# Input-projection weight split moved to an accumulating DMA, with mask constants built on 32 partitions and copied to the rest

A Trainium2 kernel in Tile, reviewed for correctness before it was run.

## The reference

~~~python
import jax, jax.numpy as jnp
from jax import lax
import numpy as np
D_MODEL = 1024
BATCH = 1
SEQ = 512
DEPTH = 1
DEC_BATCH = 8
DEC_SEQ = 4
PAST_LEN = 4096
PAGE_SIZE = 128
A_WIDTH = D_MODEL // 2
A_HEAD_K = 128
A_HEADS = A_WIDTH // A_HEAD_K
A_HEAD_V = A_WIDTH // A_HEADS
A_CHUNK = 64
B_WIDTH = D_MODEL // 2
B_HEAD = 64
B_HEADS = B_WIDTH // B_HEAD
DECAY_LORA = 64
AAA_LORA = 64
GATE_LORA = 128
D_FF = 4 * D_MODEL
NORM_EPS = 1e-6
HGRN_NORM_EPS = 1e-5
GN_EPS = 64e-5
DECAY_SCALE = 0.6065306597126334
A_COLS = 4 * A_WIDTH
B_COLS = 3 * B_WIDTH + DECAY_LORA + AAA_LORA + GATE_LORA
GATE_COLS = 2 * D_MODEL
IN_COLS = A_COLS + B_COLS + GATE_COLS
kernel_name = "hgrn2_rwkv7_gated_hybrid_step"
def _rmsnorm(x, g, eps=NORM_EPS):
    xf = x.astype(jnp.float32)
    var = jnp.mean(jnp.square(xf), axis=-1, keepdims=True)
    return (xf * lax.rsqrt(var + eps) * g.astype(jnp.float32)).astype(x.dtype)
def _chunk_len(T):
    for c in (A_CHUNK, 32, 16, 8, 4, 2, 1):
        if T % c == 0:
            return c
    return 1
def _gla_chunked(q, k, v, logf, s0):
    B, T, H, dk = q.shape
    dv = v.shape[-1]
    C = _chunk_len(T)
    n = T // C
    def to_chunks(a):
        return a.reshape(B, n, C, H, a.shape[-1]).transpose(1, 0, 3, 2, 4)
    mask = jnp.tril(jnp.ones((C, C), dtype=bool))[:, :, None]
    def step(S, xs):
        qc, kc, vc, gc = xs
        b = jnp.cumsum(gc, axis=2)
        inter = jnp.einsum('bhtk,bhkv->bhtv', qc * jnp.exp(b), S)
        diff = b[:, :, :, None, :] - b[:, :, None, :, :]
        decay = jnp.exp(jnp.where(mask, diff, -jnp.inf))
        att = jnp.einsum('bhtk,bhtsk,bhsk->bhts', qc, decay, kc)
        intra = jnp.einsum('bhts,bhsv->bhtv', att, vc)
        b_last = b[:, :, -1:, :]
        S_new = S * jnp.exp(b_last[:, :, 0, :, None]) + jnp.einsum(
            'bhsk,bhsv->bhkv', kc * jnp.exp(b_last - b), vc)
        return S_new, inter + intra
    S, o = lax.scan(step, s0, (to_chunks(q), to_chunks(k), to_chunks(v), to_chunks(logf)))
    o = o.transpose(1, 0, 3, 2, 4).reshape(B, T, H, dv)
    return o, S
def _hgrn2_branch(u_a, lb, hgrn_norm_w, s0):
    B, T, _ = u_a.shape
    uf = u_a.astype(jnp.float32)
    q, fz, i, g = jnp.split(uf, 4, axis=-1)
    lbh = lb.reshape(A_HEADS, A_HEAD_K)
    fz = fz.reshape(B, T, A_HEADS, A_HEAD_K)
    logf = jnp.log(lbh + (1.0 - lbh) * jax.nn.sigmoid(fz))
    k = (1.0 - lbh) * jax.nn.sigmoid(-fz)
    q = jax.nn.silu(q).reshape(B, T, A_HEADS, A_HEAD_K)
    i = i.reshape(B, T, A_HEADS, A_HEAD_V)
    o, S = _gla_chunked(q, k, i, logf, s0.astype(jnp.float32))
    o = o * lax.rsqrt(jnp.mean(jnp.square(o), axis=-1, keepdims=True) + HGRN_NORM_EPS)
    o = o * hgrn_norm_w.astype(jnp.float32).reshape(A_HEADS, A_HEAD_V)
    o = o.reshape(B, T, A_WIDTH) * jax.nn.silu(g)
    return o, S
def _rwkv7_branch(u_b, u_b_prev, s0, mu_shift, w_decay0, w_decay_up, a0, w_aaa_up,
                  w_gate_up, k_k, k_a, r_k, ln_x_w, ln_x_b):
    B, T, _ = u_b.shape
    f32 = jnp.float32
    ub = u_b.astype(f32)
    up = jnp.concatenate([u_b_prev.astype(f32)[:, None, :], ub[:, :-1]], axis=1)
    xm = ub + (up - ub) * mu_shift.astype(f32)
    s1, s2, s3 = B_WIDTH, 2 * B_WIDTH, 3 * B_WIDTH
    s4, s5 = s3 + DECAY_LORA, s3 + DECAY_LORA + AAA_LORA
    r, k, v = xm[..., :s1], xm[..., s1:s2], xm[..., s2:s3]
    wd, ad, gd = xm[..., s3:s4], xm[..., s4:s5], xm[..., s5:]
    logw = -DECAY_SCALE * jax.nn.sigmoid(w_decay0.astype(f32) + jnp.tanh(wd) @ w_decay_up.astype(f32))
    a = jax.nn.sigmoid(a0.astype(f32) + ad @ w_aaa_up.astype(f32))
    g = jax.nn.sigmoid(gd) @ w_gate_up.astype(f32)
    hs = (B, T, B_HEADS, B_HEAD)
    kk = (k * k_k.astype(f32)).reshape(hs)
    kk = kk / jnp.maximum(jnp.sqrt(jnp.sum(jnp.square(kk), axis=-1, keepdims=True)), 1e-12)
    k = k * (1.0 + (a - 1.0) * k_a.astype(f32))
    r, k, v, w, a = (t.reshape(hs) for t in (r, k, v, jnp.exp(logw), a))
    def step(S, xs):
        rt, wt, kt, vt, kkt, at = xs
        sk = jnp.einsum('bhij,bhj->bhi', S, kkt)
        S = S * wt[:, :, None, :] - sk[..., None] * (kkt * at)[:, :, None, :] + vt[..., None] * kt[:, :, None, :]
        return S, jnp.einsum('bhij,bhj->bhi', S, rt)
    tr = lambda t: jnp.swapaxes(t, 0, 1)
    S, y = lax.scan(step, s0.astype(f32), (tr(r), tr(w), tr(k), tr(v), tr(kk), tr(a)))
    y = tr(y)
    mean = jnp.mean(y, axis=-1, keepdims=True)
    var = jnp.mean(jnp.square(y - mean), axis=-1, keepdims=True)
    yn = (y - mean) * lax.rsqrt(var + GN_EPS)
    yn = yn * ln_x_w.astype(f32).reshape(B_HEADS, B_HEAD) + ln_x_b.astype(f32).reshape(B_HEADS, B_HEAD)
    bonus = jnp.sum(r * k * r_k.astype(f32), axis=-1, keepdims=True) * v
    o = (yn + bonus).reshape(B, T, B_WIDTH) * g
    return o, S
def _layer(x, h_prev, s_a, s_b, lb, norm_mix_g, w_in, mu_shift, w_decay0, w_decay_up, a0,
           w_aaa_up, w_gate_up, k_k, k_a, r_k, ln_x_w, ln_x_b, hgrn_norm_w, w_a_out, w_b_out,
           w_out, norm_mlp_g, w_up, w_down):
    h = _rmsnorm(x, norm_mix_g)
    u = jnp.einsum('btd,dc->btc', h, w_in)
    u_a = u[..., :A_COLS]
    u_b = u[..., A_COLS:A_COLS + B_COLS]
    u_g = u[..., A_COLS + B_COLS:]
    u_b_prev = h_prev @ w_in[:, A_COLS:A_COLS + B_COLS]
    o_a, s_a_new = _hgrn2_branch(u_a, lb, hgrn_norm_w, s_a)
    o_b, s_b_new = _rwkv7_branch(u_b, u_b_prev, s_b, mu_shift, w_decay0, w_decay_up, a0,
                                 w_aaa_up, w_gate_up, k_k, k_a, r_k, ln_x_w, ln_x_b)
    y_a = o_a.astype(x.dtype) @ w_a_out
    y_b = o_b.astype(x.dtype) @ w_b_out
    gate_a = jax.nn.sigmoid(u_g[..., :D_MODEL])
    gate_b = jax.nn.sigmoid(u_g[..., D_MODEL:])
    x = x + (gate_a * y_a + gate_b * y_b) @ w_out
    h2 = _rmsnorm(x, norm_mlp_g)
    x = x + jnp.square(jax.nn.relu(h2 @ w_up)) @ w_down
    return x, h[:, -1, :], s_a_new, s_b_new
def _trunk(x, shift0, sa0, sb0, norm_mix_g, w_in, mu_shift, w_decay0, w_decay_up, a0, w_aaa_up,
           w_gate_up, k_k, k_a, r_k, ln_x_w, ln_x_b, lb_logits, hgrn_norm_w, w_a_out, w_b_out,
           w_out, norm_mlp_g, w_up, w_down, norm_final_g, state_dtype):
    lb_all = jnp.cumsum(jax.nn.softmax(lb_logits.astype(jnp.float32), axis=0), axis=0)
    shifts, sas, sbs = [], [], []
    for l in range(DEPTH):
        x, sh, sa, sb = _layer(
            x, shift0[l], sa0[l], sb0[l], lb_all[l], norm_mix_g[l], w_in[l], mu_shift[l],
            w_decay0[l], w_decay_up[l], a0[l], w_aaa_up[l], w_gate_up[l], k_k[l], k_a[l], r_k[l],
            ln_x_w[l], ln_x_b[l], hgrn_norm_w[l], w_a_out[l], w_b_out[l], w_out[l],
            norm_mlp_g[l], w_up[l], w_down[l])
        shifts.append(sh)
        sas.append(sa.astype(state_dtype))
        sbs.append(sb.astype(state_dtype))
    y = _rmsnorm(x, norm_final_g)
    return y, jnp.stack(sas, axis=0), jnp.stack(sbs, axis=0), jnp.stack(shifts, axis=0)
def setup_inputs(seed: int = 0) -> dict:
    key = jax.random.key(seed)
    ks = jax.random.split(key, 32)
    f32 = jnp.float32
    nrm = lambda k, shape, s: jax.random.normal(k, shape, f32) * s
    L = DEPTH
    return {
        "x_prompt": nrm(ks[0], (BATCH, SEQ, D_MODEL), 1.0),
        "x_sample": nrm(ks[1], (DEC_BATCH, DEC_SEQ, D_MODEL), 1.0),
        "state_hgrn": nrm(ks[2], (L, DEC_BATCH, A_HEADS, A_HEAD_K, A_HEAD_V), 0.3),
        "state_wkv": nrm(ks[3], (L, DEC_BATCH, B_HEADS, B_HEAD, B_HEAD), 0.3),
        "state_shift": nrm(ks[4], (L, DEC_BATCH, D_MODEL), 1.0),
        "norm_mix_g": 1.0 + nrm(ks[5], (L, D_MODEL), 0.02),
        "w_in": nrm(ks[6], (L, D_MODEL, IN_COLS), D_MODEL ** -0.5),
        "mu_shift": jax.random.uniform(ks[7], (L, B_COLS), f32),
        "w_decay0": nrm(ks[8], (L, B_WIDTH), 0.5),
        "w_decay_up": nrm(ks[9], (L, DECAY_LORA, B_WIDTH), DECAY_LORA ** -0.5),
        "a0": nrm(ks[10], (L, B_WIDTH), 0.3),
        "w_aaa_up": nrm(ks[11], (L, AAA_LORA, B_WIDTH), AAA_LORA ** -0.5),
        "w_gate_up": nrm(ks[12], (L, GATE_LORA, B_WIDTH), GATE_LORA ** -0.5),
        "k_k": 0.85 + nrm(ks[13], (L, B_WIDTH), 0.05),
        "k_a": 1.0 + nrm(ks[14], (L, B_WIDTH), 0.05),
        "r_k": nrm(ks[15], (L, B_HEADS, B_HEAD), 0.1),
        "ln_x_w": 1.0 + nrm(ks[16], (L, B_WIDTH), 0.02),
        "ln_x_b": nrm(ks[17], (L, B_WIDTH), 0.02),
        "lb_logits": nrm(ks[18], (L + 1, A_WIDTH), 0.5),
        "hgrn_norm_w": 1.0 + nrm(ks[19], (L, A_WIDTH), 0.02),
        "w_a_out": nrm(ks[20], (L, A_WIDTH, D_MODEL), A_WIDTH ** -0.5),
        "w_b_out": nrm(ks[21], (L, B_WIDTH, D_MODEL), B_WIDTH ** -0.5),
        "w_out": nrm(ks[22], (L, D_MODEL, D_MODEL), D_MODEL ** -0.5),
        "norm_mlp_g": 1.0 + nrm(ks[23], (L, D_MODEL), 0.02),
        "w_up": nrm(ks[24], (L, D_MODEL, D_FF), D_MODEL ** -0.5),
        "w_down": nrm(ks[25], (L, D_FF, D_MODEL), D_FF ** -0.5),
        "norm_final_g": 1.0 + nrm(ks[26], (D_MODEL,), 0.02),
    }
def reference(x_prompt, x_sample, state_hgrn, state_wkv, state_shift, norm_mix_g, w_in, mu_shift,
              w_decay0, w_decay_up, a0, w_aaa_up, w_gate_up, k_k, k_a, r_k, ln_x_w, ln_x_b,
              lb_logits, hgrn_norm_w, w_a_out, w_b_out, w_out, norm_mlp_g, w_up, w_down,
              norm_final_g):
    weights = (norm_mix_g, w_in, mu_shift, w_decay0, w_decay_up, a0, w_aaa_up, w_gate_up, k_k,
               k_a, r_k, ln_x_w, ln_x_b, lb_logits, hgrn_norm_w, w_a_out, w_b_out, w_out,
               norm_mlp_g, w_up, w_down, norm_final_g)
    sdt = state_hgrn.dtype
    bp = x_prompt.shape[0]
    shift0 = jnp.zeros((DEPTH, bp, D_MODEL), x_prompt.dtype)
    sa0 = jnp.zeros((DEPTH, bp, A_HEADS, A_HEAD_K, A_HEAD_V), jnp.float32)
    sb0 = jnp.zeros((DEPTH, bp, B_HEADS, B_HEAD, B_HEAD), jnp.float32)
    y_prompt, hgrn_p, wkv_p, shift_p = _trunk(x_prompt, shift0, sa0, sb0, *weights, sdt)
    y_sample, hgrn_s, wkv_s, shift_s = _trunk(x_sample, state_shift, state_hgrn, state_wkv,
                                              *weights, sdt)
    return (y_prompt, y_sample, hgrn_p, wkv_p, shift_p, hgrn_s, wkv_s, shift_s)
_first_inputs = setup_inputs
def setup_inputs(seed=0):
    import zlib
    import numpy as np
    out = dict(_first_inputs(seed))
    spreads = {}
    factors = {'k_k': 4.453,
     'ln_x_w': 8.0,
     'ln_x_b': 8.0,
     'hgrn_norm_w': 8.0,
     'norm_mlp_g': 3.387,
     'norm_final_g': 2.792}
    for name, (base, spread) in spreads.items():
        noise = np.random.default_rng([zlib.crc32(name.encode()), seed]).standard_normal(out[name].shape)
        drawn = base * np.exp(spread * noise) if base else spread * noise
        out[name] = __import__('jax').numpy.asarray(drawn.astype(out[name].dtype))
    for name, factor in factors.items():
        out[name] = (out[name] * factor).astype(out[name].dtype)
    return out
_narrow_inputs = setup_inputs
def setup_inputs(seed=0):
    out = dict(_narrow_inputs(seed))
    wider = {'k_k': 5.01, 'ln_x_w': 4.25, 'ln_x_b': 4.15, 'hgrn_norm_w': 4.07, 'norm_final_g': 3.15}
    for name, times in wider.items():
        mean = out[name].mean()
        out[name] = (mean + times * (out[name] - mean)).astype(out[name].dtype)
    return out
_drawn_inputs = setup_inputs
def setup_inputs(seed=0):
    import zlib
    import numpy as np
    out = dict(_drawn_inputs(seed))
    spreads = {}
    factors = {}
    for name, (base, spread) in spreads.items():
        noise = np.random.default_rng([zlib.crc32(name.encode()), seed]).standard_normal(out[name].shape)
        drawn = base * np.exp(spread * noise) if base else spread * noise
        out[name] = __import__('jax').numpy.asarray(drawn.astype(out[name].dtype))
    for name, factor in factors.items():
        out[name] = (out[name] * factor).astype(out[name].dtype)
    return out
~~~

## The kernel before

This version passed the check below.

Parts that the change does not touch are left out, as marked.

~~~python
from contextlib import ExitStack
import concourse.bass as bass
import concourse.tile as tile
from concourse import mybir
from concourse._compat import with_exitstack
from concourse.masks import make_identity
F32 = mybir.dt.float32
F32R = mybir.dt.float32r
BF16 = mybir.dt.bfloat16
I32 = mybir.dt.int32
AF = mybir.ActivationFunctionType
ALU = mybir.AluOpType
AX = mybir.AxisListType
D = 1024
SEQ = 512
NB = 8
NT = 4
NSMP = NB * NT
TOK = SEQ + NSMP
COLS = TOK + NB
HALF = TOK // 2
BHALF = COLS // 2
BCUT = 256
A0 = 0
B0 = 2048
G0 = 3840
DSC = 0.6065306597126334
NORM_EPS = 1e-6
HGRN_EPS = 1e-5
GN_EPS = 64e-5
NS_X = 28
NS_Y = 12
NS_O = 12
NS_M = 43
NST = 3
NKEEP = 2
TORD = (1, 0, 3, 2, 4)
STARTUP = "s0 t01 n01 s1 t11 s2 t00 t10 n00 s3 t41 t21 t40 w n10 n11 t20 s4 n21 t30 n20 t31 n30 n40 n41 n31"
WPOS = 1
SQV = (1, 0, 0, 1, 1)
LOP = (1, 1, 1, 1, 1, 0, 1, 1, 1, 0)
PQ, LQ, ZQ, TQ = 0, 0, 1, 0
POOL_LO = 1
QUANT, FINE = 12, 4
NEED = "l0 k0 k1 r0 v0 r1 v1 l1 f0 q0 i0 g0 f1 q1 i1 g1 f2 q2 i2 g2 k2 k3 r2 r3 v2 v3 f3 q3 i3 g3"
FILL = "G8 G10 G2 G1 G3 G7 G13 G4 G11 G15 G9 G12 G5 G6 G14 G0"
X_WORK = "rw0 rw1"
Y_WORK = "hg0 hg1 hg2 hg3 rs hs"
WAIT, SOFT = object(), object()
class Clock:
    def __init__(self):
        self.ready, self.used, self.by, self.tags, self.busy = {}, {}, {}, {}, {}
        self.pe, self.gemm, self.lane, self.late = 0.0, True, None, []
    def start(self):
        self.__init__()
    def place(self, eng, t, cost):
        b = self.busy.setdefault(eng, [])
        k = len(b)
        while k and b[k - 1][1] > t:
            k -= 1
        while k < len(b) and b[k][0] < t + cost:
            t = max(t, b[k][1])
            k += 1
        b.insert(k, (t, t + cost))
# ... lines 65 to 77 left out
    def note(self, eng, cost, outs, ins, lane):
# ... lines 79 to 88 left out
        if eng == "PE":
            if r > self.pe + 0.2:
                self.late.append((self.pe, r - self.pe, outs[0].name))
            self.pe = end = max(self.pe, r) + cost
            end += 0.15
# ... lines 94 to 156 left out
def hybrid_step(ctx: ExitStack, tc: tile.TileContext, i, o):
    nc = tc.nc
    clock = Clock()
    V, A, P, T = (Timed(e, n, clock) for e, n in ((nc.vector, "V"), (nc.scalar, "A"), (nc.gpsimd, "P"), (nc.tensor, "PE")))
    SY = Timed(nc.sync, "S", clock)
    DQ = A
    QS = SY, A, P
    uid = [0]
    def nm(s):
        uid[0] += 1
        return f"{s}{uid[0]}"
    const = ctx.enter_context(tc.tile_pool(name="const", bufs=1))
    small = ctx.enter_context(tc.tile_pool(name="small", bufs=2))
    pipe = ctx.enter_context(tc.tile_pool(name="pipe", bufs=3))
    dram = ctx.enter_context(tc.tile_pool(name="dram", bufs=1, space=bass.MemoryType.DRAM))
    psd = ctx.enter_context(tc.tile_pool(name="psd", bufs=3, space=bass.MemoryType.PSUM))
    pystack, pxstack = ExitStack(), ExitStack()
    psy = pystack.enter_context(tc.tile_pool(name="psy", bufs=2, space=bass.MemoryType.PSUM))
    pse = pxstack.enter_context(tc.tile_pool(name="pse", bufs=1, space=bass.MemoryType.PSUM))
    psr = pxstack.enter_context(tc.tile_pool(name="psr", bufs=1, space=bass.MemoryType.PSUM))
    op = ctx.enter_context(tc.tile_pool(name="op", bufs=NS_O))
    yp_ = ctx.enter_context(tc.tile_pool(name="yp", bufs=NS_Y))
    hstack = ExitStack()
    hp = hstack.enter_context(tc.tile_pool(name="hp", bufs=1))
    krp = hstack.enter_context(tc.tile_pool(name="krp", bufs=2))
    xp_ = hstack.enter_context(tc.tile_pool(name="xp", bufs=NS_X))
    def S(n, dt=F32, name="s"):
        return xp_.tile([128, 552], dt, tag="x", name=nm(name))[:, 0:n]
    def Y(n, dt=F32, name="y"):
        return yp_.tile([128, 552], dt, tag="y", name=nm(name))[:, 0:n]
    def O(n, dt=F32, name="o"):
        return op.tile([128, 552], dt, tag="o", name=nm(name))[:, 0:n]
    def ph(name="ph"):
        return psd.tile([128, 512], F32, tag="d", name=nm(name))
    def pe(name="pe"):
        return pse.tile([128, 2, 512], F32, tag="e", name=nm(name))
    def pr(name="pr"):
        return psr.tile([128, 512], F32, tag="r", name=nm(name))
    def py(name="py"):
        return psy.tile([128, 512], F32, tag="y", name=nm(name))
# ... lines 197 to 208 left out
    LX, LZ = Lane(S, two_x, one_x), Lane(S, two_x, one_x)
    LY = Lane(Y, lambda name: [py(name), py(name)], py)
    def mm(out, lhsT, rhs, start=True, stop=True):
        T.matmul(out, lhsT, rhs, start=start, stop=stop)
    def act(out, in_, func=AF.Copy, **kw):
        A.activation(out=out, in_=in_, func=func, **kw)
    def tt(out, a, b, op, eng=None):
# ... lines 216 to 220 left out
    def rsq(x, scale=None, eps=None):
        n, m = x.shape
        y, t = (small.tile([128, 16], F32, tag=f"rs{e}", name=nm("rs"))[0:n, 0:m] for e in range(2))
        if scale is not None:
            tsc(x, x, scale, ALU.mult, eps, ALU.add)
        tsc(y.bitcast(I32), x.bitcast(I32), 1, ALU.arith_shift_right)
        tsc(y.bitcast(I32), y.bitcast(I32), -1.0, ALU.mult, 1597463007.0, ALU.add)
        for it in range(3):
            tt(t, y, y, ALU.mult)
            stt(t, t, -0.5, x, ALU.mult, ALU.mult)
            stt(x if it == 2 else y, t, 1.5, y, ALU.add, ALU.mult)
    ident = const.tile([128, 128], F32, name="ident")
    make_identity(nc, ident)
    eps_n = const.tile([128, 1], F32, name="eps_n")
    P.memset(eps_n, NORM_EPS)
    class W:
        pass
    def split(st):
        w = W()
        w.hi = pipe.tile([128, 1024], F32R, tag="whi", name=nm("whi"))
        w.lo = pipe.tile([128, 1024], F32R, tag="wlo", name=nm("wlo"), bufs=3)
        act(w.hi, st)
        tt(w.lo, st, w.hi.bitcast(F32), ALU.subtract)
        return w
    def load8(src, c):
        st = pipe.tile([128, 1024], F32, tag="stage", name=nm("st"), bufs=NST)
        SY.dma_start(out=st.rearrange("p (k c) -> p k c", k=8),
                          in_=src[:, c:c + 128].rearrange("(k p) c -> p k c", p=128))
        return st
    warm = small.tile([128, 1], F32, tag="warm", name="warm", bufs=1)
    act(warm, eps_n, AF.Sqrt)
    xin = {}
    gm_r = Y(128, name="gm_r")[0:8]
    gmix = const.tile([128, 8], F32, name="gmix")
    for t in TORD:
        if t == TORD[WPOS]:
            pre = load8(i["w_in"][0], B0 + 128 * 12)
        xt = (S, O)[t % 2]
        xt = [xt(512, name="xin") for _ in range(2)]
        for e in range(2):
            if t < 4:
                SY.dma_start(out=xt[e], in_=i["x_prompt"][0, 128 * t:128 * t + 128, 512 * e:512 * e + 512])
            else:
                SY.dma_start(out=xt[e][0:32, :],
                                  in_=i["x_sample"].rearrange("b t d -> (b t) d")[:, 512 * e:512 * e + 512])
                A.dma_start(out=xt[e][32:40, :], in_=i["state_shift"][0, :, 512 * e:512 * e + 512])
# ... lines 267 to 272 left out
    h_hi = hp.tile([128, 8, COLS], F32R, name="h_hi")
    h_lo = hp.tile([128, 8, COLS], F32R, name="h_lo")
    xt_d = dram.tile([128, 8, TOK], F32, name="xt_d")
    ssx = small.tile([128, 16], F32, tag="ssx", name="ssx", bufs=1)
    sh = {}
    def stats(t):
        n = 128 if t < 4 else NSMP + NB
        xt = xin[t]
        s_ = ssx[0:n, 2 * t:2 * t + 1]
# ... lines 282 to 288 left out
        tt(s_, s_, ssx[0:n, 2 * t + 1:2 * t + 2], ALU.add)
        act(s_, s_, AF.Sqrt, scale=1.0 / D, bias=eps_n[0:n])
        V.reciprocal(out=s_, in_=s_)
        pb = py("pv_pb")
# ... lines 293 to 295 left out
    def transposed(t, e):
        n = 128 if t < 4 else NSMP + NB
        m = 128 if t < 4 else NSMP
        px = ph("pv_px").rearrange("p (k c) -> p k c", c=128)
# ... lines 300 to 304 left out
    def normed(t, e):
        n = 128 if t < 4 else NSMP + NB
        m = 128 if t < 4 else NSMP
        c0 = 128 * t
# ... lines 309 to 316 left out
        tt(h_lo[:, k4, c0:c0 + n], hf[:, :, 0:n], h_hi[:, k4, c0:c0 + n].bitcast(F32), ALU.subtract,
           P if LOP[2 * t + e] else V)
    for u in STARTUP.split():
        if u == "w":
            pre = split(pre)
        elif u[0] == "s":
            stats(TORD[int(u[1])])
        else:
            {"t": transposed, "n": normed}[u[0]](TORD[int(u[1])], int(u[2]))
    class Late:
        def __getattr__(self, name):
            def call(*a, **kw):
                return tc.keep_in_program_order(getattr(nc.gpsimd, name)(*a, **kw))
            return call
    late = Late()
    ones = const.tile([128, 128], F32, name="ones")
    I2 = const.tile([128, 64], F32, name="I2")
    msk = const.tile([128, 2, 64], F32, name="msk")
    lmk = const.tile([128, 6, 32], F32, name="lmk")
    smk = const.tile([128, 64], F32, name="smk")
    bmk = const.tile([128, NB], F32, name="bmk")
    hm = const.tile([128, 2], F32, name="hm")
    mneg = const.tile([128, 1], F32, name="mneg")
    def consts1():
        late.memset(ones, 1.0)
        tt(I2, ident[:, 0:64], ident[:, 64:128], ALU.add, late)
        late.memset(hm, 0.0)
        for h in range(4):
            late.memset(hm[32 * h:32 * h + 32, h % 2:h % 2 + 1], 1.0)
        late.memset(msk, 1.0)
        late.memset(msk[64:128, 0, :], -1.0)
        for c in range(2):
            for m in range(2):
                late.affine_select(out=msk[64 * c:64 * c + 64, m, :], in_=msk[64 * c:64 * c + 64, m, :],
                                pattern=[[1, 64]], compare_op=ALU.is_ge if m else ALU.is_gt,
                                fill=0.0, base=0, channel_multiplier=-1)
    def consts2():
        late.memset(lmk, 1.0)
        for l, h in enumerate((16, 8, 4, 2, 1)):
            nb = 32 // (2 * h)
            for b in range(4):
                v = lmk[32 * b:32 * b + 32, l, :].rearrange("p (n w) -> p n w", n=nb)
                late.memset(v[:, :, 0:h], 0.0)
                late.affine_select(out=v, in_=v, pattern=[[-2 * h, nb], [0, 2 * h]], compare_op=ALU.is_ge,
                                fill=0.0, base=0, channel_multiplier=1)
                late.affine_select(out=v, in_=v, pattern=[[2 * h, nb], [0, 2 * h]], compare_op=ALU.is_gt,
                                fill=0.0, base=h, channel_multiplier=-1)
        for b in range(4):
            v = lmk[32 * b:32 * b + 32, 5, :]
            late.affine_select(out=v, in_=v, pattern=[[1, 32]], compare_op=ALU.is_equal, fill=0.0, base=0,
                            channel_multiplier=-1)
    def consts3():
        late.memset(smk, 1.0)
        for b in range(4):
            for n in range(2):
                v = smk[32 * b:32 * b + 32, 32 * n:32 * n + 32]
                late.affine_select(out=v, in_=v, pattern=[[1, 32]], compare_op=ALU.is_ge if n else ALU.is_gt, fill=0.0,
                                base=0, channel_multiplier=-1)
                v = v.rearrange("p (n w) -> p n w", w=NT)
                late.affine_select(out=v, in_=v, pattern=[[-NT, NB], [0, NT]], compare_op=ALU.is_ge, fill=0.0, base=0,
                                channel_multiplier=1)
        late.memset(bmk, 1.0)
        for b in range(4):
            v = bmk[32 * b:32 * b + 32]
            late.affine_select(out=v, in_=v, pattern=[[-NT, NB]], compare_op=ALU.is_ge, fill=0.0, base=0,
                            channel_multiplier=1)
            late.affine_select(out=v, in_=v, pattern=[[NT, NB]], compare_op=ALU.is_gt, fill=0.0, base=NT,
                            channel_multiplier=-1)
        late.memset(mneg, 0.0)
        for h in range(2):
            late.memset(mneg[64 * h:64 * h + 32], -1.0)
    rst64 = const.tile([128, SEQ], BF16, name="rst64")
    V.memset(rst64, 1.0)
    V.memset(rst64.rearrange("p (n w) -> p n w", w=64)[:, :, 0:1], 0.0)
    rst128 = const.tile([128, SEQ], BF16, name="rst128")
    V.memset(rst128, 1.0)
    V.memset(rst128.rearrange("p (n w) -> p n w", w=128)[:, :, 0:1], 0.0)
    rst4 = const.tile([128, 128], BF16, name="rst4")
    V.memset(rst4, 1.0)
    V.memset(rst4.rearrange("p (n w) -> p n w", w=4)[:, :, 0:1], 0.0)
    rows = [("mu_shift", 14), ("w_decay0", 4), ("a0", 4), ("k_k", 4), ("k_a", 4), ("r_k", 4), ("ln_x_w", 4),
            ("ln_x_b", 4), ("hgrn_norm_w", 4), ("lb_logits", 8), ("norm_mlp_g", 8)]
    nrow = sum(n for _, n in rows)
    prm_r = S(128, name="prm_r")[0:nrow]
    prm = const.tile([128, nrow], F32, name="prm")
    pofs = {}
    r0 = 0
    for name, n in rows:
        src = i[name]
# ... lines 406 to 420 left out
    def load4(src, c):
        st = pipe.tile([128, 1024], F32, tag="stage", name=nm("st"), bufs=NST)
        SY.dma_start(out=st.rearrange("p (k c) -> p k c", k=4),
                          in_=src[:, c:c + 256].rearrange("(k p) c -> p k c", p=128))
        return st
    def gemm(ps, w_hi, w_lo, x_hi, x_lo, n, first=True, last=True, late=0):
        K = len(w_hi)
        seq = [(w_hi, x_hi), (w_lo, x_hi), (w_hi, x_lo)]
        order = [(s, k) for s in range(3) for k in range(K - late)]
        order += [(s, k) for k in range(K - late, K) for s in range(3)]
        for s, k in order:
            w, x = seq[s]
# ... lines 433 to 435 left out
    def gemm_h(w_hi, w_lo, x_hi, x_lo, cuts, name):
        K = len(w_hi)
# ... lines 438 to 446 left out
        return res
    def column(tok):
        n = int(tok[1:])
        if tok[0] in "lrkv":
            return B0 + 128 * ({"r": 0, "k": 4, "v": 8, "l": 12}[tok[0]] + n)
        return G0 + 128 * n if tok[0] == "G" else A0 + 512 * "qfig".index(tok[0]) + 128 * n
    need, fill, done, held, plan = NEED.split(), FILL.split(), set(), [0], []
    loaded, weights = {}, {column("l0"): pre}
    def choose():
        if need and (held[0] + (1, 2)[need[0][0] == "f"] + 3 <= NS_O or not fill):
            if need[0][0] != "l":
                held[0] += (1, 2)[need[0][0] == "f"]
            return need.pop(0)
        return fill.pop(0) if fill else None
    def plan_to(n):
        while len(plan) < n and (need or fill):
            plan.append(choose())
    def ahead(c):
        for n, tok in enumerate(plan[0:3]):
            if tok not in loaded:
                loaded[tok] = load8(i["w_in"][0], column(tok))
        for tok in plan[0:2]:
            if tok in loaded and column(tok) not in weights:
                weights[column(tok)] = split(loaded[tok])
        return weights.pop(c)
    def in_unit(c, cuts=(0, HALF, TOK)):
        w = ahead(c)
        wh = [w.hi[:, 128 * k:128 * k + 128] for k in range(8)]
        wl = [w.lo[:, 128 * k:128 * k + 128] for k in range(8)]
        return gemm_h(wh, wl, [h_hi[:, k] for k in range(8)], [h_lo[:, k] for k in range(8)], cuts, "in_unit_ps")
    def b_unit(jt):
        c = BCUT if jt >= 12 else BHALF
        ps = in_unit(B0 + 128 * jt, (0, c, COLS))
        U = O(552, name="U")
        act(U[:, 0:c], ps[0])
        act(U[:, c:COLS], ps[1])
        d = O(TOK, name="d")
        us, ds = (t_[:, SEQ:TOK].rearrange("p (b t) -> p b t", b=NB) for t_ in (U, d))
        tt(d[:, 1:SEQ], U[:, 0:SEQ - 1], U[:, 1:SEQ], ALU.subtract)
        P.tensor_scalar(out=d[:, 0:1], in0=U[:, 0:1], scalar1=-1.0, scalar2=0.0, op0=ALU.mult, op1=ALU.add)
        tt(ds[:, :, 1:NT], us[:, :, 0:NT - 1], us[:, :, 1:NT], ALU.subtract, P)
        tt(ds[:, :, 0], U[:, TOK:COLS], us[:, :, 0], ALU.subtract, P)
        xm = O(TOK, name="xm")
        stt(xm, d, pv("mu_shift", jt), U[:, 0:TOK], ALU.mult, ALU.add)
        return xm
# ... lines 492 to 521 left out
    def lora_in(kind):
        x = b_unit(12 + kind)
        if kind:
            act(x, x, AF.Tanh, scale=0.5)
            tsc(x, x, 0.5, ALU.mult, 0.5, ALU.add, eng=P)
            act(gd_h, x)
# ... lines 528 to 540 left out
    pcs = small.tile([128, 4, 8], F32, tag="pcs", name="pcs", bufs=1)
    bones = const.tile([128, 128], F32R, name="bones")
# ... lines 543 to 547 left out
    zb_d = [dram.tile([4, 16, 32, 32], F32, name=f"zb_d{g}") for g in range(2)]
    xz_d = [dram.tile([4, 16, 32, 32], F32, name=f"xz_d{g}") for g in range(2)]
    gb_d = dram.tile([128, 4, TOK], F32, name="gb_d")
# ... lines 551 to 555 left out
    gs = const.tile([128, 8, 4, NSMP], F32, name="gs")
    sa_d = dram.tile([128, 2, 2, TOK], F32, name="sa_d")
    def decay_and_a(p, sig, al):
        for e, (x, b) in enumerate(((sig, "w_decay0"), (al, "a0"))):
            act(h2(x), lora(e, p), AF.Tanh, scale=0.5, bias=pv(b, p))
            tsc(x, x, 0.5, ALU.mult, 0.5, ALU.add, eng=P)
    sig, al = {}, {}
# ... lines 563 to 584 left out
    def halves(x):
        hi, lo = S(TOK, F32R, "sxh"), S(TOK, F32R, "sxl")
        act(hi, x)
        tt(lo, x, hi.bitcast(F32), ALU.subtract, P if POOL_LO else V)
        return hi, lo
    def head_sums(hi, lo):
        ps = pe("head_sums_ps")[:, :, 0:HALF]
        for k, y in enumerate((hi, lo)):
            for j in range(2):
                mm(ps[:, j], bones, y[:, j * HALF:(j + 1) * HALF], k == 0, k == 1)
        return ps
    def rw_batch(pairs, xk, xr, xv):
# ... lines 597 to 600 left out
        for p in pairs:
            sq = S(TOK, name="sq")
            act(sq, xk[p], AF.Square, scale=pv("k_k", p))
            sqp[p] = halves(sq)
        yield
# ... lines 606 to 625 left out
        for q, p in enumerate(pairs):
# ... lines 627 to 635 left out
            b8 = b.rearrange("p (n w) -> p n w", w=64)
            act(pw[:, :, 1:65], b8, AF.Exp, scale=-DSC)
            act(b, b, AF.Exp, scale=DSC)
            P.tensor_copy(out=pcs[:, p, :], in_=pw[:, :, 64])
            yield SOFT
# ... lines 641 to 654 left out
            KR[p] = krp.tile([128, 2, 8, 64], F32, tag="kr", name=nm("kr"))
# ... lines 656 to 733 left out
    def rw_inverse(g):
        bn = small.tile([128, 416], F32, tag="bn", name=nm("bn"), bufs=1)
        x = small.tile([128, 416], F32, tag="xi", name=nm("xi"), bufs=1)
# ... lines 737 to 790 left out
        D = Dg[g] = S(512, name="D16").rearrange("p (b t) -> p b t", b=16)
# ... lines 792 to 794 left out
    def rw_solve(pairs):
        XT, YT = S(512, name="XT"), S(512, name="YT")
        XT, YT = (t.rearrange("p (q b t) -> p q b t", q=2, b=8) for t in (XT, YT))
        for q, p in enumerate(pairs):
            D = Dg[p // 2][:, 8 * q:8 * q + 8, :]
# ... lines 800 to 802 left out
            for hf in range(2):
                act(TTp[p][:, :, 32 * hf:32 * hf + 32], D, AF.Copy, scale=hm[:, hf:hf + 1])
        yield
        py = LX.one("rw_solve_py").rearrange("p (q b t) -> p q b t", q=2, b=8)
# ... lines 807 to 824 left out
    GQ = {}
    def rw_affine(g):
        todo = [(2 * g + e, e, j) for e in range(2) for j in range(2)]
        before = None
        for step in todo + [None]:
# ... lines 830 to 838 left out
            if step:
# ... lines 840 to 845 left out
                W = S(512, name="W1").rearrange("p (h n w) -> p h n w", h=2, n=4)
                act(W[64:128], pw[64:128, :, :, 0:64])
                for i2 in range(2):
                    act(VU[g, 2 * j + i2][64:128, :, e].rearrange("p n h w -> p h n w"),
                        pw[64:128, :, 2 * i2:2 * i2 + 2, 64:128], AF.Copy, scale=-1.0)
                before = p, e, j, W
            yield
    def rw_chain(g):
        pairs = (2 * g, 2 * g + 1)
        hs = (slice(0, 64), slice(64, 128))
        ST = [S(512, name="st").rearrange("p (n e w) -> p n e w", n=4, e=2) for _ in range(2)]
# ... lines 857 to 867 left out
        for n in range(1, 8):
# ... lines 869 to 872 left out
            for e, p in enumerate(pairs):
                st = ST[n // 4][:, n % 4, e, :]
                stt(st, ps[:, e, :], pcs[:, p, n:n + 1], st, ALU.mult, ALU.add)
            yield
        py_ = [t.rearrange("p (n w) -> p n w", w=64) for t in LX.two("rw_chain_py")]
# ... lines 878 to 899 left out
    def gn(y, ng, S):
        s1 = small.tile([128, 8], F32, tag="gs1", name=nm("gs1"))[:, 0:ng]
# ... lines 902 to 906 left out
        s2 = small.tile([128, 8], F32, tag="gs2", name=nm("gs2"))[:, 0:ng]
# ... lines 908 to 910 left out
    ob_d = dram.tile([128, 4, TOK], F32, name="ob_d")
    def rw_out(p):
# ... lines 913 to 917 left out
        og = S(SEQ, name="og")
        act(og, pt, AF.Identity, scale=pv("ln_x_w", p), bias=pv("ln_x_b", p))
        tt(og, og, bv[p][:, 0:SEQ], ALU.add)
        tt(og, og, gB[:, 0:SEQ], ALU.mult)
# ... lines 922 to 924 left out
    def rw_state(L, p):
# ... lines 926 to 932 left out
        for q in range(4):
            T.transpose(ps[:, q, :], sn[:, q].rearrange("p h k -> p (h k)"), ident)
        s0T[p] = L.S(512, name="s0T").rearrange("p (b v) -> p b v", b=NB)
        act(s0T[p].rearrange("p b v -> p (b v)"), ps.rearrange("p q c -> p (q c)"))
        yield
    def rw_sample(L):
# ... lines 939 to 947 left out
        tt(bm, bs, sig.rearrange("p q c -> p (q c)"), ALU.subtract)
        act(pS, bs, AF.Exp, scale=-DSC)
        act(bm, bm, AF.Exp, scale=-DSC)
        act(bs, bs, AF.Exp, scale=DSC)
        tt(kr[:, :, 0], kkn, q4(bm), ALU.mult)
        tt(kr[:, :, 1], xr_, q4(pS), ALU.mult)
        tt(be[:, :, 0], kka, q4(bs), ALU.mult)
        tt(be[:, :, 1], kp, q4(bs), ALU.mult)
        pc = pS.rearrange("p (q b t) -> p q b t", q=4, t=NT)[:, :, :, NT - 1]
        bd = L.S(512, name="bd").rearrange("p (q m c) -> p q m c", q=4, m=4)
        for m in range(4):
            tt(bd[:, :, m].rearrange("p q (b t) -> p q b t", t=NT),
               be[:, :, m % 2].rearrange("p q (b t) -> p q b t", t=NT), bc(pc, 3, NT), ALU.mult)
        vx = L.S(512, name="vx").rearrange("p (q m c) -> p q m c", q=4, m=4)
        P.memset(vx, 0.0)
# ... lines 963 to 966 left out
        for p in range(4):
            for h in range(2):
                mm(ps[64 * h:64 * h + 64, p, :], be[64 * h:64 * h + 64, p].rearrange("p m c -> p (m c)"),
                   kr[64 * h:64 * h + 64, p].rearrange("p m c -> p (m c)"))
        tt(ms, ps, bc(smk, 1, 4), ALU.mult)
        for src, dst in ((bd, bt), (vx, uv)):
            if src is vx:
# ... lines 974 to 982 left out
        for p in range(4):
            for q in (p, p + 1) if p % 2 == 0 else ():
                kms[q] = km = L.S(544, name="km")
                P.memset(km, 0.0)
                P.tensor_copy(out=km.rearrange("p (b w) -> p b w", w=68)[:, :, 0:64]
                              .rearrange("p b (m t) -> p b m t", m=2)[:, :, :, 0:NT],
                              in_=kr[:, q].rearrange("p m (b t) -> p b m t", t=NT))
            if p % 2 == 0:
                yield
            km = kms[p]
            for b in range(NB):
                for h in range(2):
                    mm(pz[64 * h:64 * h + 64, p, :], km[64 * h:64 * h + 64, 64 * b:64 * b + 64],
# ... lines 996 to 1025 left out
        for p in range(4):
            act(og[:, p, :], pt[:, p, :], AF.Identity, scale=pv("ln_x_w", p), bias=pv("ln_x_b", p))
        tt(gs[:, 6], bvs, og, ALU.add)
        done.add("rs")
        def masked(p):
            um = L.S(512, name="um").rearrange("p (b w) -> p b w", b=NB)
            tt(um, bc(u[:, p, :], 1, NB), bc(bmk, 2, 64), ALU.mult)
            return um
        um = masked(0)
        yield
        for p in range(5):
            if p < 4:
                pn = L.one("rw_sample_pn").rearrange("p (b w) -> p b w", b=NB)
                for h in range(2):
                    mm(pn[64 * h:64 * h + 64], bt[64 * h:64 * h + 64, p, :], um[64 * h:64 * h + 64])
# ... lines 1041 to 1083 left out
    gt_d = dram.tile([16, 128, TOK], F32, name="gt_d")
    def gate_unit(j):
        ps = in_unit(G0 + 128 * j)
        g = O(TOK, name="gt")
        for j_ in range(2):
            act(g[:, j_ * HALF:(j_ + 1) * HALF], ps[j_], AF.Tanh, scale=0.5)
        SY.dma_start(out=gt_d[j], in_=g)
    lbt = small.tile([128, 4, 4], F32, tag="lbt", name="lbt", bufs=1)
# ... lines 1092 to 1103 left out
    ga = const.tile([128, 5, 4, NSMP], F32, name="ga")
    ss_h = const.tile([128, 4, 4], F32, name="ss_h")
    xq, xk2, xb, xvv, xg = {}, {}, {}, {}, {}
    oa_d = dram.tile([128, 4, TOK], F32, name="oa_d")
    def a_unit(kind, h):
        ps = in_unit(A0 + 512 * kind + 128 * h)
        hv = lambda t: [(t[:, 0:HALF], ps[0]), (t[:, HALF:TOK], ps[1])]
        if kind in (0, 3):
            x = O(TOK, name="xq")
            (xq if kind == 0 else xg)[h] = x
            for t, p_ in hv(x):
                act(t, p_, AF.Tanh, scale=0.5)
                stt(t, t, 1.0, p_, ALU.add, ALU.mult)
            P.tensor_copy(out=ga[:, 4 if kind else 0, h, :], in_=x[:, SEQ:TOK])
        elif kind == 1:
# ... lines 1119 to 1122 left out
            act(xb[h], xk2[h], AF.Sigmoid)
            act(xk2[h], xk2[h], AF.Sigmoid, scale=-1.0)
            tsc(xk2[h], xk2[h], omlb[:, h:h + 1], ALU.mult)
            act(xb[h], xb[h], AF.Ln, scale=omlb[:, h:h + 1], bias=lb[:, h:h + 1])
            P.tensor_copy(out=ga[:, 1, h, :], in_=xb[h][:, SEQ:TOK])
            P.tensor_copy(out=ga[:, 2, h, :], in_=xk2[h][:, SEQ:TOK])
# ... lines 1129 to 1142 left out
    def hg_head(L, h):
# ... lines 1144 to 1151 left out
        def level(hw):
            E = L.S(SEQ, name="E")
# ... lines 1154 to 1171 left out
        for e in range(2):
            tt(sm[e], pl[e].rearrange("p (c l t) -> p c l t", c=2, l=6), bc(lmk, 1, 2), ALU.mult)
        for hw in (32, 64):
            level(hw)
# ... lines 1176 to 1186 left out
        for hw, po_ in ((64, p64), (32, p32)):
            X = lev[hw]
# ... lines 1189 to 1203 left out
        el = small.tile([128, 4], F32, tag="el", name=nm("el"))
# ... lines 1205 to 1215 left out
        for c in range(4):
            mm(pk[:, c, :], kt[:, c, :], vt[:, c, :])
        st = L.S(512, name="hst").rearrange("p (c t) -> p c t", c=4)
        act(st[:, 0, :], pk[:, 0, :])
        for c in range(1, 4):
            stt(st[:, c, :], st[:, c - 1, :], el[:, c:c + 1], pk[:, c, :], ALU.mult, ALU.add)
        DQ.dma_start(out=o["hg_p"][0, 0, h], in_=st[:, 3, :])
        yield
        po = L.one("hg_head_po").rearrange("p (c t) -> p c t", c=4)
        for c in range(4):
            mm(po[:, c, :], at[:, c, :], vt[:, c, :], True, c == 0)
            if c:
                mm(po[:, c, :], qh[:, 128 * c:128 * c + 128], st[:, c - 1, :], False, True)
        y = L.S(512, name="hy").rearrange("p (c t) -> p c t", c=4)
        act(y, po, AF.Copy, scale=0.5)
        jk = L.S(512, name="jk").rearrange("p (c t) -> p c t", c=4)
        for c in range(4):
# ... lines 1233 to 1244 left out
    def hg_sample(L):
# ... lines 1246 to 1254 left out
        V.tensor_tensor_scan(b, rst4, lf, 0.0, ALU.mult, ALU.add)
        b4 = b.rearrange("p (n t) -> p n t", t=NT)
        X1 = L.S(128, name="X1")
        decayed(X, q, k, b, E, 2)
        decayed(X1, q, k, b, E, 1)
        act(qh, b, AF.Exp)
        tt(kh.rearrange("p (n t) -> p n t", t=NT), b4[:, :, NT - 1:NT].to_broadcast([128, 32, NT]), b4, ALU.subtract)
        act(kh, kh, AF.Exp)
        P.tensor_copy(out=el, in_=qh.rearrange("p (n t) -> p n t", t=NT)[:, :, NT - 1])
        tt(qh, qh, q, ALU.mult)
        tt(kh, kh, k, ALU.mult)
# ... lines 1266 to 1272 left out
        T.transpose(pv_[:, 0:128], v, ident)
        tt(sm, pl, lmk[:, 3:6, :], ALU.mult)
        V.tensor_reduce(out=at, in_=sm.rearrange("p l t -> p t l"), axis=AX.X, op=ALU.add)
        act(tv, pv_[:, 0:128])
        tk, vs, x3s = [], [], []
        for src, lo in ((kh, 1), (v, 2)):
            x3 = L.S(384, F32R, name="x3").rearrange("p (h m t) -> p h m t", h=4, m=3)
            s4 = src.rearrange("p (h t) -> p h t", h=4)
            for m in range(3):
                if m != lo:
                    act(x3[:, :, m], s4)
            tt(x3[:, :, lo], s4, x3[:, :, 0].bitcast(F32), ALU.subtract)
            x3s.append(x3)
        yield
# ... lines 1287 to 1297 left out
        for h in range(4):
            if h % 2 == 0:
                P.memset(qm[h // 2], 0.0)
            P.tensor_copy(out=qm[h // 2][:, 256 * (h % 2):256 * (h % 2) + 288].rearrange("p (b w) -> p b w", w=36)[:, :, 0:NT],
                          in_=qh[:, 32 * h:32 * h + 32].rearrange("p (b t) -> p b t", t=NT))
        for e in range(2):
            ss_ = [L.S(512, name="s0A").rearrange("p (b v) -> p b v", b=4) for _ in range(4)]
# ... lines 1305 to 1307 left out
            for b_ in range(4 * e, 4 * e + 4):
                for h in range(4):
                    mm(po[32 * h:32 * h + 32, :], qm[h // 2][:, 256 * (h % 2) + 32 * b_:256 * (h % 2) + 32 * b_ + 32], ss_[h][:, b_ % 4, :],
                       b_ == 0, b_ == NB - 1)
            def masked(h):
                vm = L.S(512, F32R, name="svm").rearrange("p (b v) -> p b v", b=4)
                tt(vm[0:96], bc(vs[0:96, h].bitcast(F32), 1, 4), bc(bmk[0:96, 4 * e:4 * e + 4], 2, 128), ALU.mult)
                tt(ss_[h], ss_[h], bc(el[:, 8 * h + 4 * e:8 * h + 4 * e + 4], 2, 128), ALU.mult)
                return vm
# ... lines 1317 to 1328 left out
        for h in range(4):
            r = slice(32 * h, 32 * h + 32)
            mm(po2[r, :], at[r, :], tv[r, :])
        act(y, po, AF.Copy, scale=0.5)
        stt(y, po2, 0.5, y, ALU.mult, ALU.add)
        ss = small.tile([128, 1], F32, tag="sss", name="sss", bufs=1)
# ... lines 1335 to 1371 left out
    def drain(*ls):
        while any(L.work for L in ls):
            L = min((L for L in lanes if L.work and L.ready is not None), key=lambda L: L.ready)
# ... lines 1375 to 1379 left out
    for L, names in ((LX, X_WORK), (LY, Y_WORK)):
        for n in names.split():
            L.work.append(rw_all(int(n[2])) if n[:2] == "rw" else hg_head(L, int(n[2])) if n[:2] == "hg"
                          else states(L) if n == "rs" else hg_sample(L))
# ... lines 1384 to 1386 left out
    while plan:
        tok = plan.pop(0)
        plan_to(3)
        c, n = tok[0], int(tok[1:])
        if count in (3, 7, 10):
            (consts1, consts2, consts3)[(3, 7, 10).index(count)]()
# ... lines 1393 to 1399 left out
        else:
            gate_unit(n)
        done.add(tok)
    drain(LX, LZ)
    hstack.close()
    pxstack.close()
    mp = ctx.enter_context(tc.tile_pool(name="mp", bufs=NS_M))
    def M(n, dt=F32, name="t"):
        return mp.tile([128, 552], dt, tag="m", name=nm(name))[:, 0:n]
    def shift_rows():
        x9 = pipe.tile([128, D], F32, tag="stage", name="x9", bufs=NST)
        g9 = pipe.tile([128, D], F32, tag="stage", name="g9", bufs=NST)
        SY.dma_start(out=x9[0:1], in_=i["x_prompt"][0, SEQ - 1:SEQ, :])
        SY.dma_start(out=x9[1:9], in_=i["x_sample"][:, NT - 1, :])
        SY.dma_start(out=g9[0:9], in_=i["norm_mix_g"][0:1].to_broadcast([9, D]))
        jk = pipe.tile([128, D], F32R, tag="whi", name="jk9")
        s9 = small.tile([128, 1], F32, tag="s9", name="s9", bufs=1)
# ... lines 1417 to 1422 left out
    def half_unit(w, x_hi, x_lo, jj):
        return gemm_h([w.hi[:, 256 * k + 128 * jj:256 * k + 128 * jj + 128] for k in range(4)],
                      [w.lo[:, 256 * k + 128 * jj:256 * k + 128 * jj + 128] for k in range(4)],
                      x_hi, x_lo, (0, HALF, TOK), "half_unit_ps")
    def branch(src):
        hi, lo = [], []
        for k in range(4):
            x = O(TOK, name="ox")
            SY.dma_start(out=x, in_=src[:, k, :])
            hi.append(M(TOK, F32R, "oh"))
            lo.append(M(TOK, F32R, "ol"))
            act(hi[k], x)
            tt(lo[k], x, hi[k].bitcast(F32), ALU.subtract)
        return hi, lo
# ... lines 1437 to 1453 left out
    psm = ctx.enter_context(tc.tile_pool(name="psm", bufs=2, space=bass.MemoryType.PSUM))
    pst = ctx.enter_context(tc.tile_pool(name="pst", bufs=1, space=bass.MemoryType.PSUM))
    def pd(name="pd"):
        return psm.tile([128, 2, 512], F32, tag="m", name=nm(name))
# ... lines 1458 to 1473 left out
    shift_rows()
    def full_unit(src, c, x_hi, x_lo, ps=None, first=True, last=True, r0=0, late=0):
        st = load8(src[r0:r0 + 1024], c)
        w = split(st)
# ... lines 1478 to 1500 left out
    def row_scale():
        st = small.tile([128, 5], F32, tag="st", name="st", bufs=1)
# ... lines 1503 to 1518 left out
    ssf = small.tile([128, 8], F32, tag="ssf", name="ssf", bufs=1)
    ssp = small.tile([128, 4, 8], F32, tag="ssp", name="ssp", bufs=1)
    sss = small.tile([128, 4], F32, tag="sss2", name="sss2", bufs=1)
    yt, ys, pss_ = {}, [], []
    def finish(e, j):
# ... lines 1524 to 1530 left out
        pt = pst.tile([128, 512], F32, tag="t", name=nm("fin_t"))[:, 0:256]
# ... lines 1532 to 1643 left out
_INS = ['x_prompt', 'x_sample', 'state_hgrn', 'state_wkv', 'state_shift', 'norm_mix_g', 'w_in', 'mu_shift',
        'w_decay0', 'w_decay_up', 'a0', 'w_aaa_up', 'w_gate_up', 'k_k', 'k_a', 'r_k', 'ln_x_w', 'ln_x_b',
        'lb_logits', 'hgrn_norm_w', 'w_a_out', 'w_b_out', 'w_out', 'norm_mlp_g', 'w_up', 'w_down', 'norm_final_g']
_OUTS = [('y_p', (1, 512, 1024)), ('y_s', (8, 4, 1024)), ('hg_p', (1, 1, 4, 128, 128)), ('wkv_p', (1, 1, 8, 64, 64)),
         ('sh_p', (1, 1, 1024)), ('hg_s', (1, 8, 4, 128, 128)), ('wkv_s', (1, 8, 8, 64, 64)), ('sh_s', (1, 8, 1024))]
def kernel(**inputs):
# ... lines 1650 to 1656 left out
    for name in _INS:
        a = _np.ascontiguousarray(inputs[name])
        arrays[f"in_{name}_dram"] = a
        ins[name] = nc.dram_tensor(f"in_{name}_dram", a.shape, _mybir.dt.from_np(a.dtype), kind="ExternalInput").ap()
    for j, (name, shape) in enumerate(_OUTS):
        outs[name] = nc.dram_tensor(f"out_{j}_dram", shape, _mybir.dt.float32, kind="ExternalOutput").ap()
# ... lines 1663 to 1667 left out
~~~

## The change

The change takes work off VectorE and GpSimd while the input projection runs. For the streamed `w_in` blocks, the low half of the weight split is formed by writing the negated high half on ScalarE and adding the fp32 block onto it with a GpSimd-issued DMA. The masks `lmk`, `smk` and `bmk` are built on partitions 0 to 31 only and copied to the other three groups by DMA. The low halves of the squared keys move from GpSimd to VectorE, which leaves the GpSimd queue free to issue the new DMAs.

~~~diff
--- before.py
+++ after.py
@@ -39,9 +39,9 @@
 WPOS = 1
 SQV = (1, 0, 0, 1, 1)
 LOP = (1, 1, 1, 1, 1, 0, 1, 1, 1, 0)
 PQ, LQ, ZQ, TQ = 0, 0, 1, 0
-POOL_LO = 1
+POOL_LO = 0
 QUANT, FINE = 12, 4
 NEED = "l0 k0 k1 r0 v0 r1 v1 l1 f0 q0 i0 g0 f1 q1 i1 g1 f2 q2 i2 g2 k2 k3 r2 r3 v2 v3 f3 q3 i3 g3"
 FILL = "G8 G10 G2 G1 G3 G7 G13 G4 G11 G15 G9 G12 G5 G6 G14 G0"
 X_WORK = "rw0 rw1"
@@ -241,8 +241,16 @@
         w.lo = pipe.tile([128, 1024], F32R, tag="wlo", name=nm("wlo"), bufs=3)
         act(w.hi, st)
         tt(w.lo, st, w.hi.bitcast(F32), ALU.subtract)
         return w
+    def split_acc(st):
+        w = W()
+        w.hi = pipe.tile([128, 1024], F32R, tag="whi", name=nm("whi"))
+        w.lo = pipe.tile([128, 1024], F32R, tag="wlo", name=nm("wlo"), bufs=3)
+        act(w.hi, st)
+        act(w.lo, w.hi.bitcast(F32), AF.Copy, scale=-1.0)
+        P.dma_start(out=w.lo, in_=st, accum_op=ALU.add)
+        return w
     def load8(src, c):
         st = pipe.tile([128, 1024], F32, tag="stage", name=nm("st"), bufs=NST)
         SY.dma_start(out=st.rearrange("p (k c) -> p k c", k=8),
                           in_=src[:, c:c + 128].rearrange("(k p) c -> p k c", p=128))
@@ -349,40 +357,42 @@
             for m in range(2):
                 late.affine_select(out=msk[64 * c:64 * c + 64, m, :], in_=msk[64 * c:64 * c + 64, m, :],
                                 pattern=[[1, 64]], compare_op=ALU.is_ge if m else ALU.is_gt,
                                 fill=0.0, base=0, channel_multiplier=-1)
+    def spread(t, n):
+        for b in range(1, 4):
+            SY.dma_start(out=t[32 * b:32 * b + 32], in_=t[0:32])
     def consts2():
-        late.memset(lmk, 1.0)
+        late.memset(lmk[0:32], 1.0)
         for l, h in enumerate((16, 8, 4, 2, 1)):
             nb = 32 // (2 * h)
-            for b in range(4):
-                v = lmk[32 * b:32 * b + 32, l, :].rearrange("p (n w) -> p n w", n=nb)
-                late.memset(v[:, :, 0:h], 0.0)
-                late.affine_select(out=v, in_=v, pattern=[[-2 * h, nb], [0, 2 * h]], compare_op=ALU.is_ge,
-                                fill=0.0, base=0, channel_multiplier=1)
-                late.affine_select(out=v, in_=v, pattern=[[2 * h, nb], [0, 2 * h]], compare_op=ALU.is_gt,
-                                fill=0.0, base=h, channel_multiplier=-1)
-        for b in range(4):
-            v = lmk[32 * b:32 * b + 32, 5, :]
-            late.affine_select(out=v, in_=v, pattern=[[1, 32]], compare_op=ALU.is_equal, fill=0.0, base=0,
-                            channel_multiplier=-1)
+            v = lmk[0:32, l, :].rearrange("p (n w) -> p n w", n=nb)
+            late.memset(v[:, :, 0:h], 0.0)
+            late.affine_select(out=v, in_=v, pattern=[[-2 * h, nb], [0, 2 * h]], compare_op=ALU.is_ge,
+                               fill=0.0, base=0, channel_multiplier=1)
+            late.affine_select(out=v, in_=v, pattern=[[2 * h, nb], [0, 2 * h]], compare_op=ALU.is_gt,
+                               fill=0.0, base=h, channel_multiplier=-1)
+        v = lmk[0:32, 5, :]
+        late.affine_select(out=v, in_=v, pattern=[[1, 32]], compare_op=ALU.is_equal, fill=0.0, base=0,
+                           channel_multiplier=-1)
+        spread(lmk, 6)
     def consts3():
-        late.memset(smk, 1.0)
-        for b in range(4):
-            for n in range(2):
-                v = smk[32 * b:32 * b + 32, 32 * n:32 * n + 32]
-                late.affine_select(out=v, in_=v, pattern=[[1, 32]], compare_op=ALU.is_ge if n else ALU.is_gt, fill=0.0,
-                                base=0, channel_multiplier=-1)
-                v = v.rearrange("p (n w) -> p n w", w=NT)
-                late.affine_select(out=v, in_=v, pattern=[[-NT, NB], [0, NT]], compare_op=ALU.is_ge, fill=0.0, base=0,
-                                channel_multiplier=1)
-        late.memset(bmk, 1.0)
-        for b in range(4):
-            v = bmk[32 * b:32 * b + 32]
-            late.affine_select(out=v, in_=v, pattern=[[-NT, NB]], compare_op=ALU.is_ge, fill=0.0, base=0,
-                            channel_multiplier=1)
-            late.affine_select(out=v, in_=v, pattern=[[NT, NB]], compare_op=ALU.is_gt, fill=0.0, base=NT,
-                            channel_multiplier=-1)
+        late.memset(smk[0:32], 1.0)
+        for n in range(2):
+            v = smk[0:32, 32 * n:32 * n + 32]
+            late.affine_select(out=v, in_=v, pattern=[[1, 32]], compare_op=ALU.is_ge if n else ALU.is_gt, fill=0.0,
+                               base=0, channel_multiplier=-1)
+            v = v.rearrange("p (n w) -> p n w", w=NT)
+            late.affine_select(out=v, in_=v, pattern=[[-NT, NB], [0, NT]], compare_op=ALU.is_ge, fill=0.0, base=0,
+                               channel_multiplier=1)
+        late.memset(bmk[0:32], 1.0)
+        v = bmk[0:32]
+        late.affine_select(out=v, in_=v, pattern=[[-NT, NB]], compare_op=ALU.is_ge, fill=0.0, base=0,
+                           channel_multiplier=1)
+        late.affine_select(out=v, in_=v, pattern=[[NT, NB]], compare_op=ALU.is_gt, fill=0.0, base=NT,
+                           channel_multiplier=-1)
+        spread(smk, 64)
+        spread(bmk, NB)
         late.memset(mneg, 0.0)
         for h in range(2):
             late.memset(mneg[64 * h:64 * h + 32], -1.0)
     rst64 = const.tile([128, SEQ], BF16, name="rst64")
@@ -466,9 +476,9 @@
             if tok not in loaded:
                 loaded[tok] = load8(i["w_in"][0], column(tok))
         for tok in plan[0:2]:
             if tok in loaded and column(tok) not in weights:
-                weights[column(tok)] = split(loaded[tok])
+                weights[column(tok)] = split_acc(loaded[tok])
         return weights.pop(c)
     def in_unit(c, cuts=(0, HALF, TOK)):
         w = ahead(c)
         wh = [w.hi[:, 128 * k:128 * k + 128] for k in range(8)]
~~~

## The check

The check is the build for the chip, then a run in the instruction-level simulator with its race detector on. The run must end, and the outputs must be finite and agree with the reference within bounds. The ways it can end:

A. it passes
B. a data race: two accesses to the same memory (SBUF, PSUM or DRAM) that nothing orders, a PSUM bank conflict among them
C. a semaphore race: a wait that different increments can meet, or an increment or clear that is not ordered with a wait and can change what the wait sees
D. deadlock or hang: instructions wait on each other for ever, whether the build finds the cycle, the simulator stops, or the run times out
E. NaN or inf turns up in an output or on the way
F. wrong values: finite, but they differ from the reference by more than the check allows
G. a read of memory that was never written or still holds another tile's data, or an access out of bounds
H. the build refuses the kernel: no space, an operand or instruction that the hardware rules do not allow, or a check of the builder such as low-precision accumulation
I. the chip stops the program with an error

## The review, before the run

**`split_acc`, ordering.** ScalarE writes `w.hi`, then `act(w.lo, w.hi.bitcast(F32), AF.Copy, scale=-1.0)`, then `P.dma_start(out=w.lo, in_=st, accum_op=ALU.add)`. The DMA reads and writes `w.lo`. The ScalarE write and the DMA write cover the same bytes, so Tile orders the DMA behind ScalarE even if it records the operand only as an output. The matmuls read `w.lo` after the DMA's completion. Each destination element is named once, and no second accumulate touches the tile. No race found.

**`split_acc`, slots.** `stage` has `NST=3` slots, `whi` 3 and `wlo` 3. `ahead` loads at most `plan[0:3]` and splits `plan[0:2]`, as before. The last reader of `st` is now the DMA, so a stage slot frees later. Every release still depends only on earlier instructions, so no cycle appears. `pre` still goes through `split`.

**`split_acc`, legality.** The destination is F32R and the source is F32, so this DMA both accumulates and casts. The Trainium skill's page "DMA: Bandwidth & Descriptors" ties each of those to the GpSimd queue, and `P` is that queue. It also speaks of accumulates into SBUF. No page says that the two features may be combined with F32R. A row is 1024 elements, under the 2048-element limit the page gives for the inline add. The output keeps dtype F32R, so the matmul operand is still produced as F32R.

**`split_acc`, numerics.** `-hi` is exact in F32R because `hi` is already rounded. If the add is done in fp32 and rounded on the write, `st - hi` matches the old VectorE subtraction. If the source were cast to F32R before the add, it would round to `hi` and `lo` would be zero. That would drop the `(w_lo, x_hi)` pass of `gemm_h` for nearly every `w_in` block. Adding in fp32 and converting at the output is the more natural reading. This line deserves the least trust.

**Masks.** In the old loops each 32-partition group had the same pattern, base and `channel_multiplier`, taken relative to the slice start. Groups 1 to 3 therefore equal group 0, and copying partitions 0:32 gives the same values. `spread` runs b = 1, 2, 3 and covers partitions 32 to 127. Before that, `lmk[0:32]`, `smk[0:32]` and `bmk[0:32]` are each fully set by `memset`, including `lmk` level 5. The argument `n` is unused and harmless.

**Mask ordering.** `spread` is called after the last `affine_select` on its tile. The SBUF-to-SBUF DMAs read 0:32 and write disjoint partitions, so source and destination do not overlap. Readers such as `bc(lmk, 1, 2)`, `bc(smk, 1, 4)` and `bmk[0:96, ...]` span the copied rows and wait on those DMAs. The copies are traced inside `consts2` and `consts3`, at the same counts as before. The late GpSimd instructions keep program order, and the copies on the sync queue depend only on earlier work.

**`POOL_LO = 0`.** The subtraction in `halves` runs on VectorE with the same operands and F32R output. Both inputs start at partition 0.

**Emission order.** `Clock` costs steer how the lanes interleave, so the new costs can shift the order in which tiles are taken from the `x` pool (28) and the `o` pool (12). The `held` guard still limits the needed units. A slot deadlock at build is possible but nothing visible points to one.

**Uninitialised reads.** `w.lo` is written whole by ScalarE before the DMA reads it, and `mneg` and `hm` are unchanged. None found.

Chances: A 60%, B 3%, C 1%, D 6%, E 1%, F 12%, G 2%, H 14%, I 1%.

Forecast: A.

## The result

The version passed the check. It also gave the right result on a Trainium2 chip.

## Which parts matter

Each of these was run through the same check:

- the change without its part at lines 43 to 43 (from `POOL_LO = 1`) of the kernel before: passed the check
- the change without its part at lines 353 to 384 (from `def consts2():`) of the kernel before: passed the check

## Why

The version passed, and so did two variants: one that kept `POOL_LO = 1`, and one that kept the old mask builders. Both variants still contain `split_acc`, so the accumulating DMA was in all three passing runs. No run shows the change without `split_acc`; the version before the change is the nearest.

**Ordering on `w.lo`.** `act(w.lo, w.hi.bitcast(F32), AF.Copy, scale=-1.0)` writes the tile and `P.dma_start(out=w.lo, in_=st, accum_op=ALU.add)` writes it again. Both touch the same pool tile, so Tile puts the DMA after ScalarE and the matmuls after the DMA. When a later block reuses the `wlo` slot, its first write waits for those matmuls, which in turn waited for the DMA. The add therefore has no other access to its bytes in flight. An access to the same bytes that Tile does not track, or a second accumulate on them with no wait, would lose that protection.

**Operand rules.** The DMA goes out on `P`. Both the accumulate and the F32 to F32R cast are tied to the GpSimd queue. Issuing it on `SY` would break that rule (not run). The build accepted the two features together in one transfer.

**Value of the low half.** `w.hi` has already been rounded to F32R, so its negation is exact. An fp32 add of `st` followed by one rounding on the write gives the old `tt(w.lo, st, w.hi.bitcast(F32), ALU.subtract)`. A dropped `scale=-1.0` would make `w.lo` about twice the weight, and `gemm_h` would add that product to the result (not run). The outputs agree within the bounds in the simulator, and the chip gave the right result. The bounds are not printed, so the runs do not prove that `lo` is bit-equal to the old value. They also do not show how far a zero `lo` would have moved the outputs.

**Masks.** The old loops used the same pattern, base and `channel_multiplier` on each 32-partition slice, so the four groups were equal as long as `affine_select` counts partitions from its slice start, which the passing runs agree with. `spread` runs b = 1, 2, 3 and fills partitions 32 to 127 from `t[0:32]`. It is called after the last `affine_select` on each tile, so Tile makes the copies wait for the finished group. Source and destination partitions are disjoint. With `range(1, 3)`, partitions 96 to 127 would never be written and `bc(lmk, 1, 2)` would read memory that was never written (not run). A `spread` traced before the selects would copy unmasked ones (not run). The run with the old builders also passed, so the new and old masks both meet the bounds.

**`POOL_LO`.** In the printed code the flag chooses the engine for the subtraction in `halves`. Both settings passed with the rest of the change in place.

**Slots.** `stage`, `whi` and `wlo` hold three slots each. The DMA is now the last reader of `st`, but the release still depends only on earlier code. The build found no deadlock in any of the three runs.

## On a chip

The simulator's model of the accumulate fixes the order of add and cast, and a chip's inline add need not round the same way; nothing shown states the chip's order for an F32R destination. The run on a Trainium2 chip gave the right result, so whichever order the chip uses met its comparison; the run does not show which order that is.

## The review in hindsight

The forecast was right. The step that ruled out a race was to treat `w.lo` as one tile with two writers and to find Tile's order between them: "The ScalarE write and the DMA write cover the same bytes, so Tile orders the DMA behind ScalarE". That argument holds even if the operand is recorded only as an output.

The mask argument, that each group "had the same pattern, base and `channel_multiplier`, taken relative to the slice start", can be checked from the printed code as far as the arguments go; that they count from the slice start is not printed, and the passing runs with the old and the new builders agree with it.

The doubt over casting before or after the add was placed on the right line. It was closed by calling one reading "more natural", not by a line of code or a page, so that step was a judgement. The passing runs support it without measuring `lo` itself.

## What to carry to other kernels

When an elementwise subtract becomes an accumulating DMA, check at least four things: the destination is fully written first, both writes name the same tile, nothing else touches those bytes until completion, and the issuing queue allows accumulate and cast. The Trainium skill's page "DMA: Bandwidth & Descriptors" ties both features to GpSimd and says that nothing holds the bytes between the accumulate's read and its write. When a constant is built on one partition group and copied, show that the old groups were equal, that the copies cover all the remaining partitions, and that they come after the last edit.
